# A change to a kernel

A Trainium2 kernel in raw Bass. Each change is traced through the code before it is run; then its result is given, and at the end why.

## The inputs

From the reference program:

~~~python
D_MODEL = 2048
BATCH = 1
SEQ = 256
DEPTH = 1
HEAD_DIM = 128
A_Q_HEADS = 8
A_KV_HEADS = 2
A_WINDOW = 128
A_BLOCK = 128
B_HEADS = 8
GRID_W = 64
B_WIN_R = 8
B_WIN_C = 16
B_QBLK_R = 8
B_QBLK_C = 16
D_FF = 5632
MACARON_W = 0.5
RMS_EPS = 1e-6
NEG_INF = -1e30
A_Q_W = A_Q_HEADS * HEAD_DIM
A_KV_W = A_KV_HEADS * HEAD_DIM
B_W = B_HEADS * HEAD_DIM
IN_PROJ_W = A_Q_W + 2 * A_KV_W + 3 * B_W + 2 * D_MODEL
kernel_name = "hybrid_window_gqa_natten2d_macaron"
_drawn_inputs = setup_inputs
def setup_inputs(seed: int = 0) -> dict:
    key = jax.random.key(seed)
    ks = jax.random.split(key, 20)
    f32 = jnp.float32
    def w(k, shape, fan_in):
        return jax.random.normal(k, shape, f32) * (fan_in ** -0.5)
    def gain(k):
        return 1.0 + 0.05 * jax.random.normal(k, (DEPTH, D_MODEL), f32)
    return {
        "x": jax.random.normal(ks[0], (BATCH, SEQ, D_MODEL), f32),
        "ffn1_pre_g": gain(ks[1]),
        "ffn1_w_in": w(ks[2], (DEPTH, D_MODEL, 2 * D_FF), D_MODEL),
        "ffn1_w_out": w(ks[3], (DEPTH, D_FF, D_MODEL), D_FF),
        "ffn1_post_g": gain(ks[4]),
        "mix_pre_g": gain(ks[5]),
        "w_in": w(ks[6], (DEPTH, D_MODEL, IN_PROJ_W), D_MODEL),
        "b_gate": 0.01 * jax.random.normal(ks[7], (DEPTH, 2 * D_MODEL), f32),
        "sink_a": jax.random.normal(ks[8], (DEPTH, A_Q_HEADS), f32),
        "rpb_b": 0.02 * jax.random.normal(ks[9], (DEPTH, B_HEADS, 2 * B_WIN_R - 1, 2 * B_WIN_C - 1), f32),
        "w_up_a": w(ks[10], (DEPTH, A_Q_W, D_MODEL), A_Q_W),
        "w_up_b": w(ks[11], (DEPTH, B_W, D_MODEL), B_W),
        "w_out": w(ks[12], (DEPTH, D_MODEL, D_MODEL), D_MODEL),
        "mix_post_g": gain(ks[13]),
        "ffn2_pre_g": gain(ks[14]),
        "ffn2_w_in": w(ks[15], (DEPTH, D_MODEL, 2 * D_FF), D_MODEL),
        "ffn2_w_out": w(ks[16], (DEPTH, D_FF, D_MODEL), D_FF),
        "ffn2_post_g": gain(ks[17]),
    }
def setup_inputs(seed=0):
    import zlib
    import numpy as np
    out = dict(_drawn_inputs(seed))
    spreads = {}
    factors = {'b_gate': 8.0, 'rpb_b': 6.602, 'ffn2_post_g': 3.582}
    for name, (base, spread) in spreads.items():
        noise = np.random.default_rng([zlib.crc32(name.encode()), seed]).standard_normal(out[name].shape)
        drawn = base * np.exp(spread * noise) if base else spread * noise
        out[name] = __import__('jax').numpy.asarray(drawn.astype(out[name].dtype))
    for name, factor in factors.items():
        out[name] = (out[name] * factor).astype(out[name].dtype)
    return out
~~~

## The kernel

This version passes the check below. Parts that the changes do not touch are left out, as marked.

~~~python
import concourse.bass as bass
from concourse import mybir
import numpy as np
F32 = mybir.dt.float32
F32R = mybir.dt.float32r
ALU = mybir.AluOpType
ACT = mybir.ActivationFunctionType
AX = mybir.AxisListType
P = 128
SEQ = 256
TT = SEQ // P
D = 2048
DC = D // P
DFF = 5632
FC = DFF // P
NB = 512
QK_BLOCKS = 9
GATE_BLOCKS = 2 * D // NB
A_Q, A_KV, B_H = 8, 2, 8
HD = 128
SCALE = HD ** -0.5
GRID_W, ROWS = 64, SEQ // 64
RPB_C = 31
RPB_USED = 2 * ROWS - 1
PADW = 2 * GRID_W - 1
EPS = 1e-6
RAW = 4
WS = 8
SKEW = 8
UNITS = 24
LATE = 8
XT_PIECES = [(0, 1), (1, 1)] + [(c, 2) for c in range(2, DC, 2)]
RPB_FIRST = 32
RPB_EVERY = 36
WARM = 18
FFN_IN_BLOCKS = 2 * DFF // NB
OUT_BLOCKS = D // NB
C_F1IN = 0
C_F1OUT = C_F1IN + FFN_IN_BLOCKS * DC
C_QKV = C_F1OUT + OUT_BLOCKS * FC
C_GATE = C_QKV + QK_BLOCKS * DC
C_UP = C_GATE + GATE_BLOCKS * DC
C_WOUT = C_UP + OUT_BLOCKS * 2 * A_Q
C_F2IN = C_WOUT + OUT_BLOCKS * DC
C_F2OUT = C_F2IN + FFN_IN_BLOCKS * DC
C_END = C_F2OUT + OUT_BLOCKS * FC
B_F1IN = 0
B_F1OUT = B_F1IN + FFN_IN_BLOCKS
B_QKV = B_F1OUT + OUT_BLOCKS
B_GATE = B_QKV + QK_BLOCKS
B_UP = B_GATE + GATE_BLOCKS
B_WOUT = B_UP + 2 * OUT_BLOCKS
B_F2IN = B_WOUT + OUT_BLOCKS
B_F2OUT = B_F2IN + FFN_IN_BLOCKS
B_END = B_F2OUT + OUT_BLOCKS
M_F1 = 0
M_MIX = FFN_IN_BLOCKS // 2
# ... lines 58 to 60 left out
Z_QK = Z_N1 + 1
Z_MIX = Z_QK + 7
Z_N2 = Z_MIX + OUT_BLOCKS
Z_F2 = Z_N2 + 1
QK_HEADS = [(0, 4), (4, 4), (8, 2), (10, 4), (14, 4), (18, 4), (22, 4)]
SLOPES = [2.0 ** (-8.0 * (i + 1) / A_Q) for i in range(A_Q)]
def freed_before(b):
    return b // 2 * TT
CROSSED = ([(0, c) for c in range(12)] + [(1, c) for c in range(12)] + [(0, c) for c in range(12, DC)]
           + [(1, c) for c in range(12, DC)])
def chunks_through(b):
    if b == B_QKV:
        return C_QKV + DC + SKEW
    if b in (B_WOUT, B_WOUT + 1):
        return C_WOUT + len(CROSSED) - 4 * (B_WOUT + 1 - b)
    for first_b, first_c, chunks in ((B_F2OUT, C_F2OUT, FC), (B_F2IN, C_F2IN, DC), (B_WOUT, C_WOUT, DC), (B_UP, C_UP, 8),
                                     (B_QKV, C_QKV, DC), (B_F1OUT, C_F1OUT, FC), (B_F1IN, C_F1IN, DC)):
        if b >= first_b:
            return first_c + (b - first_b + 1) * chunks
def in_second_ring(c):
    return any(n - WS <= c < n or n + WS <= c < n + 2 * WS for n in (C_QKV, C_F2IN))
def slots_of(c):
    return 2 * WS if any(n - WS <= c < n + 2 * WS for n in (C_QKV, C_F2IN)) else WS
def roots_through(norm, t=0):
    return norm + norm // 2 + 1 + (t if norm % 2 else 0)
def unit_tile(u):
    if u < 2 * SKEW:
        return u % SKEW, range(u // SKEW, u // SKEW + 1)
    return u - SKEW, range(TT)
def layer_kernel(nc, x, ffn1_pre_g, ffn1_w_in, ffn1_w_out, ffn1_post_g, mix_pre_g, w_in, b_gate,
                 sink_a, rpb_b, w_up_a, w_up_b, w_out, mix_post_g, ffn2_pre_g, ffn2_w_in,
                 ffn2_w_out, ffn2_post_g, alibi_dist, natten_mask, x_turned, pre_gains, out):
    from contextlib import ExitStack
    ctx = ExitStack()
    with ctx:
        at = [((nc.sbuf_base + 31) // 32) * 32]
        def place(name, shape, dt, offset=None):
            size = int(np.prod(shape[1:])) * 4
            if offset is None:
                size = -(-size // 32) * 32
                offset = at[0]
                at[0] += size
            return nc.alloc_sbuf_tensor_at(name, shape, dt, offset=offset), offset
        h, _ = place("h", [P, TT, D], F32)
        XH, _ = place("XH", [P, DC, SEQ], F32R)
        XL, o_xl = place("XL", [P, DC, SEQ], F32R)
        MH, o_m = place("MH", [P, FC, SEQ], F32R)
        ML, _ = place("ML", [P, FC, SEQ], F32R)
        raw, _ = place("raw", [P, RAW, 2, NB], F32)
        WH, _ = place("WH", [P, WS, NB], F32R)
        WL, _ = place("WL", [P, WS, NB], F32R)
        tmp, o_tmp = place("tmp", [P, TT, NB], F32)
        YL, o_yl = place("YL", [P, 8, 2, SEQ], F32R)
        ident, _ = place("ident", [P, P], F32)
        gainT, _ = place("gainT", [P, 3 * DC], F32)
        sink, _ = place("sink", [P, A_Q], F32)
        ssq, _ = place("ssq", [P, 6, TT, OUT_BLOCKS], F32)
        ms, _ = place("ms", [P, 6, TT], F32)
        rstd, _ = place("rstd", [P, 6, TT], F32)
        neghalf, _ = place("neghalf", [P, TT], F32)
        smax, _ = place("smax", [P, 16, TT], F32)
        nmax, _ = place("nmax", [P, 16, TT], F32)
        psum_, _ = place("psum_", [P, 16, TT], F32)
        esink, _ = place("esink", [P, 16, TT], F32)
        rinv, _ = place("rinv", [P, 16, TT], F32)
        fg, _ = place("fg", [P, TT, D], F32, o_yl)
        gp_ffn, _ = place("gp_ffn", [P, D], F32, o_xl)
        o = o_m
        QT, _ = place("QT", [P, 26, SEQ], F32, o); o += 26 * SEQ * 4
        V, _ = place("V", [P, TT, 10 * HD], F32, o); o += TT * 10 * HD * 4
        o_gates = o
        gates, _ = place("gates", [P, TT, 2 * D], F32, o); o += TT * 2 * D * 4
        biasB, _ = place("biasB", [P, B_H, TT, SEQ], F32, o)
        YH, _ = place("YH", [P, 8, 2, SEQ], F32R, o); o += 8 * 2 * SEQ * 4
        distA, _ = place("distA", [P, TT, SEQ], F32, o); o += TT * SEQ * 4
        o_mask = o
        maskB, _ = place("maskB", [P, TT, SEQ], F32, o); o += TT * SEQ * 4
        assert o == o_m + 2 * FC * SEQ * 4
        gp_mix, _ = place("gp_mix", [P, D], F32, o_gates)
        EH, _ = place("EH", [P, WS, NB], F32R, o_m)
        EL, _ = place("EL", [P, WS, NB], F32R, o_m + FC * SEQ * 4)
        prob = [place("prob_b", [P, TT, SEQ], F32)[0],
                place("prob_a", [P, TT, SEQ], F32, o_mask)[0]]
        Zprob, _ = place("Zprob", [P, 4 * TT * SEQ // 2], F32, o_tmp)
        Yprob = [place("Yprob0", [P, 4, TT * SEQ // 2], F32, o_yl + 12288)[0],
                 place("Yprob1", [P, 4, TT * SEQ // 2], F32, o_m)[0]]
        pscr = nc.dram_tensor("turned_probs", [P * 2 * TT * SEQ], F32)
        rpad, _ = place("rpad", [B_H * RPB_USED, PADW], F32, o_yl)
        xT, _ = place("xT", [P, DC, SEQ], F32, o_yl)
        Z, _ = place("Z", [P, TT, NB], F32, o_yl + 4096)
        Y, _ = place("Y", [P, TT, NB], F32, o_yl + 8192)
        Z2, _ = place("Z2", [P, TT, NB], F32, o_yl + 12288)
        Y2, _ = place("Y2", [P, TT, NB], F32, o_yl)
        Zmix, _ = place("Zmix", [P, TT, NB], F32, o_m)
        Ymix, _ = place("Ymix", [P, TT, NB], F32, o_m + 4096)
        zscr = nc.dram_tensor("turned_blocks", [TT * P * NB], F32)
        zscr2 = nc.dram_tensor("turned_blocks2", [TT * P * NB], F32)
        rscr = nc.dram_tensor("rpb_padded", [B_H * RPB_USED * GRID_W * PADW], F32)
        acc = ctx.enter_context(nc.psum_tensor("acc", [P, 4, NB], F32))
        tp = ctx.enter_context(nc.psum_tensor("tp", [P, 4, NB], F32))
        def weight_hi(c):
            return (EH if in_second_ring(c) else WH)[:, c % WS, :]
        def weight_lo(c):
            return (EL if in_second_ring(c) else WL)[:, c % WS, :]
        def turned(u):
            return tp[:, u % 4, 0:len(unit_tile(u)[1]) * P]
        def unit_of(x, u):
            c, tiles = unit_tile(u)
            return x[:, c, tiles[0] * P:(tiles[-1] + 1) * P]
        def prob_turned(n, kt):
            return Yprob[n // 8][:, :, :].rearrange("p i (n t k s) -> p n k t i s", n=2, t=TT, k=TT)[:, n % 2, kt, :, :, :]
        def y_bank(n):
            return tp[:, 2 - n % 2, 0:SEQ]
        def by_tile(x):
            return x.rearrange("p (t i s) -> p t i s", t=TT, i=4)
        def late_turned(a):
            return (Y, Y2)[a // 4][:, :, :].rearrange("p t (i a s) -> p a t i s", i=4, a=4)[:, a % 4, :, :, :]
        def sem(name):
            return ctx.enter_context(nc.semaphore(name))
        xT_landed = [sem(f"xT_landed{i}") for i in range(len(XT_PIECES))]
        x_landed = [sem(f"x_landed{i}") for i in range(OUT_BLOCKS)]
        even_landed = [sem(f"even_landed{i}") for i in range(2)]
        second_turned, second_stored, second_landed = map(sem, ["second_turned", "second_stored", "second_landed"])
        raw_landed = [sem(f"raw_landed{i}") for i in range(RAW)]
        gain_landed, sink_landed, post_gain_landed, gate_bias_landed, masks_landed = map(
            sem, ["gain_landed", "sink_landed", "post_gain_landed", "gate_bias_landed", "masks_landed"])
        rpb_landed = [sem(f"rpb_landed{i}") for i in range(B_H)]
        ident_ready, consts_ready, gain_ready, bias_ready = map(
            sem, ["ident_ready", "consts_ready", "gain_ready", "bias_ready"])
        pad_zeroed, pad_landed, pad_stored = map(sem, ["pad_zeroed", "pad_landed", "pad_stored"])
        hi_ready, lo_ready, chunk_done = sem("hi_ready"), sem("lo_ready"), sem("chunk_done")
        half_done = sem("half_done")
        acc_freed = [sem("acc_freed0"), sem("acc_freed1")]
        h_ready, xt_turned, xt_hi, xt_lo = map(sem, ["h_ready", "xt_turned", "xt_hi", "xt_lo"])
        squares_ready, ms_ready, rstd_ready = map(sem, ["squares_ready", "ms_ready", "rstd_ready"])
        m_ready, mt_hi, mt_lo = map(sem, ["m_ready", "mt_hi", "mt_lo"])
        blocks_turned, blocks_stored, blocks_landed = map(sem, ["blocks_turned", "blocks_stored", "blocks_landed"])
        qt_act, qt_dve = map(sem, ["qt_act", "qt_dve"])
        scores_done, logits_ready, nmax_ready, exp_ready, prob_ready = map(
            sem, ["scores_done", "logits_ready", "nmax_ready", "exp_ready", "prob_ready"])
        probs_turned, probs_stored, probs_landed, y_done, y_hi, y_lo = map(
            sem, ["probs_turned", "probs_stored", "probs_landed", "y_done", "y_hi", "y_lo"])
        sig_ready = sem("sig_ready")
        dve_step = sem("dve_step")
        stored = sem("stored")
        W1I, W1O, WIN, WOUT = ffn1_w_in, ffn1_w_out, w_in, w_out
        W2I, W2O, UPA, UPB = ffn2_w_in, ffn2_w_out, w_up_a, w_up_b
        x_tiles = x.rearrange("b (t p) d -> p (b t) d", p=P)
        out_tiles = out.rearrange("b (t p) d -> p (b t) d", p=P)
        block = ctx.enter_context(nc.Block())
        @block.sync
        def _(sp):
            def store_blocks(z, units, di):
                sp.wait_ge(blocks_turned, TT * units + TT * di)
                sp.dma_start(zscr[:].rearrange("(t p f) -> p t f", t=TT, p=P), z[:, :, :]).then_inc(blocks_stored, 16)
            def fetch_blocks(y, units, di):
                sp.wait_ge(blocks_stored, 16 * units + 16 * di)
                for j in range(4):
                    src = bass.AP(zscr, j * P, [[NB, 32], [32 * NB, TT * 4], [1, P]])
                    sp.dma_start(y[32 * j:32 * j + 32, :, :].rearrange("p t (i f) -> p (t i) f", i=4), src).then_inc(blocks_landed, 16)
            def store_probs(g):
                sp.wait_ge(probs_turned, 2 * (g + 1))
                if g:
                    sp.wait_ge(probs_landed, 64 * g)
                sp.dma_start(pscr[:].rearrange("(p f) -> p f", p=P), Zprob[:, :]).then_inc(probs_stored, 16)
            def fetch_probs(g):
                sp.wait_ge(probs_stored, 16 * (g + 1))
                if g:
                    sp.wait_ge(y_done, 2 * g)
                row = 2 * TT * SEQ
                for j in range(4):
                    src = bass.AP(pscr, j * row // 4, [[row, 32], [32 * row, 4], [1, row // 4]])
                    sp.dma_start(Yprob[g // 4][32 * j:32 * j + 32, :, :], src).then_inc(probs_landed, 16)
            def load(chunk, weights, first, chunks, block, more=0, units=None, di=0, at=0, z=Z, y=Y, gap=4):
                for k in range(0, chunks, 2):
                    if units is not None and k == at:
                        store_blocks(z, units, di)
                    if units is not None and k == at + gap:
                        fetch_blocks(y, units, di)
                    piece = (chunk + k) // 2
                    if piece >= RAW:
                        sp.wait_ge(lo_ready, 2 * (piece - RAW) + 2 + more)
                    src = weights[bass.ds(block, 1), first + k:first + k + 2, :, :].rearrange("b c p n -> p (b c) n")
                    sp.dma_start(raw[:, piece % RAW, :, :], src).then_inc(raw_landed[piece % RAW], 16)
            def store_second(n):
                sp.wait_ge(second_turned, TT * n)
                sp.dma_start(zscr2[:].rearrange("(t p f) -> p t f", t=TT, p=P), Z2[:, :, :]).then_inc(second_stored, 16)
            def fetch_second(n):
                sp.wait_ge(second_stored, 16 * n)
                for j in range(4):
                    src = bass.AP(zscr2, j * P, [[NB, 32], [32 * NB, TT * 4], [1, P]])
                    sp.dma_start(Y2[32 * j:32 * j + 32, :, :].rearrange("p t (i f) -> p (t i) f", i=4), src).then_inc(second_landed, 16)
            def enter(n, c0, weights, other, units):
                load(c0, weights, 0, SKEW, 0)
                load(c0 + SKEW, weights, 0, SKEW, other)
                load(c0 + DC, weights, SKEW, 2, 0)
                store_blocks(Z, units, 0)
                load(c0 + DC + 2, weights, SKEW + 2, 2, 0)
                store_second(n)
                fetch_blocks(Y, units, 0)
                fetch_second(n)
                load(c0 + DC + 4, weights, SKEW + 4, 4, 0)
                load(c0 + DC + SKEW, weights, SKEW, SKEW, other)
            def ffn(c_in, c_out, wi, wo, z0, begun=0):
                if begun:
# ... lines 266 to 269 left out
                load(c_in + 2 * DC, wi, 0, DC, 1)
                with sp.Fori(1, last) as i:
                    load(c_in + DC, wi, 0, DC, i + DFF // NB, i * (2 * DC), z0, i)
                    load(c_in + 2 * DC, wi, 0, DC, i + 1, i * (2 * DC))
# ... lines 274 to 279 left out
            def load_xT(i):
                c, k = XT_PIECES[i]
                sp.dma_start(xT[:, c:c + k, :], x_turned[c // 2, :, 0:k, :]).then_inc(xT_landed[i], 16)
            def load_chunk(c):
                done = raw_landed[c // 2] if c % 2 else even_landed[c // 2]
                sp.dma_start(raw[:, c // 2, c % 2, :], W1I[0, c, :, :]).then_inc(done, 16)
            load_xT(0)
            load_chunk(0)
# ... lines 288 to 299 left out
            for j in range(2):
                sp.dma_start(h[:, :, j * NB:(j + 1) * NB], x_tiles[:, :, j * NB:(j + 1) * NB]).then_inc(x_landed[j], 16)
                load(C_F1IN + 12 + 2 * j, W1I, 12 + 2 * j, 2, 0)
            for j in range(2, 4):
                sp.dma_start(h[:, :, j * NB:(j + 1) * NB], x_tiles[:, :, j * NB:(j + 1) * NB]).then_inc(x_landed[j], 16)
                load(C_F1IN + DC + 2 * j - 4, W1I, 2 * j - 4, 2, DFF // NB)
            ffn(C_F1IN, C_F1OUT, W1I, W1O, Z_F1, DC + 4)
# ... lines 307 to 340 left out
            for t in range(TT):
                for j in range(OUT_BLOCKS):
                    sp.wait_ge(h_ready, (2 * TT + t) * OUT_BLOCKS + j + 1)
                    sp.dma_start(out_tiles[:, t, j * NB:(j + 1) * NB], h[:, t, j * NB:(j + 1) * NB]).then_inc(stored, 16)
            sp.wait_ge(stored, 16 * TT * OUT_BLOCKS)
        @block.gpsimd
        def _(pool):
# ... lines 348 to 351 left out
            def inverse_root(n):
                pool.wait_ge(consts_ready, 1)
                pool.wait_ge(ms_ready, roots_through(n))
                pool.tensor_tensor(rstd[:, n, :], ms[:, n, :], neghalf[:, :], ALU.pow).then_inc(rstd_ready, 1)
            def inverse_root_of(n, t):
                pool.wait_ge(ms_ready, roots_through(n, t))
                pool.tensor_tensor(rstd[:, n, t:t + 1], ms[:, n, t:t + 1], neghalf[:, t:t + 1], ALU.pow).then_inc(rstd_ready, 1)
# ... lines 359 to 367 left out
            for hd in range(B_H):
                pool.wait_ge(chunk_done, RPB_FIRST + hd * RPB_EVERY)
                rows = slice(hd * RPB_USED, (hd + 1) * RPB_USED)
                pool.dma_start(rscr[:].rearrange("(a c b) -> a c b", c=GRID_W, b=PADW)[rows],
                               rpad[rows, :].unsqueeze(1).broadcast_to([RPB_USED, GRID_W, PADW])).then_inc(pad_stored, 16)
            pool.wait_ge(pad_stored, 16 * B_H)
            pool.wait_ge(chunk_done, C_F1OUT)
            pool.dma_start(gp_ffn[:, :], ffn1_post_g.broadcast_to([P, D])).then_inc(post_gain_landed, 16)
            for t in range(TT):
                inverse_root_of(1, t)
            pool.wait_ge(chunk_done, C_QKV)
            pool.dma_start(distA[:, :, :], alibi_dist.rearrange("(t p) k -> p t k", p=P)).then_inc(masks_landed, 16)
            pool.dma_start(maskB[:, :, :], natten_mask.rearrange("(t p) k -> p t k", p=P)).then_inc(masks_landed, 16)
            inverse_root(2)
            for hd in range(B_H):
                for r in range(ROWS):
                    pool.wait_ge(chunk_done, C_QKV + hd * DC + 12 + 4 * r)
                    half = slice((r % 2) * GRID_W, (r % 2 + 1) * GRID_W)
                    first = (hd * RPB_USED + ROWS - 1 - r) * GRID_W * PADW + GRID_W - 1
                    src = bass.AP(rscr, first, [[PADW - 1, GRID_W], [GRID_W * PADW, ROWS], [1, GRID_W]])
                    dst = biasB[half, hd, r // 2, :].rearrange("p (a b) -> p a b", a=ROWS)
                    pool.dma_start(dst, src).then_inc(rpb_landed[hd], 16)
            for b in range(GATE_BLOCKS):
                pool.wait_ge(chunk_done, C_GATE + b * DC + 2)
                if b:
                    pool.wait_ge(gate_bias_landed, 16 * TT * b)
                cols = slice(b * NB, (b + 1) * NB)
                for t in range(TT):
                    pool.dma_start(gates[:, t, cols], b_gate[:, cols].broadcast_to([P, NB])).then_inc(gate_bias_landed, 16)
            pool.wait_ge(m_ready, TT * OUT_BLOCKS)
            pool.dma_start(gp_mix[:, :], mix_post_g.broadcast_to([P, D])).then_inc(post_gain_landed, 16)
            for t in range(TT):
                inverse_root_of(3, t)
            inverse_root(4)
            pool.wait_ge(chunk_done, C_F2OUT)
            pool.dma_start(gp_ffn[:, :], ffn2_post_g.broadcast_to([P, D])).then_inc(post_gain_landed, 16)
            for t in range(TT):
                inverse_root_of(5, t)
        @block.scalar
        def _(act):
            def split_hi(c, more=0):
                if c in (0, 2):
                    act.wait_ge(even_landed[c // 2], 16)
                elif c % 2 == 0 or c in (1, 3):
                    act.wait_ge(raw_landed[c // 2 % RAW], 16 * (c // 2 // RAW + 1) + more * (16 // (2 * RAW)))
                if c >= WS:
                    act.wait_ge(chunk_done, c - slots_of(c) + 1 + more)
                act.activation(weight_hi(c), raw[:, c // 2 % RAW, c % 2, :], ACT.Copy).then_inc(hi_ready, 1)
            def first_hi(c):
                for i, (first, _) in enumerate(XT_PIECES):
                    if c == first:
                        act.wait_ge(xT_landed[i], 16)
                act.activation(XH[:, c, :], xT[:, c, :], ACT.Copy, scale=gainT[:, c:c + 1]).then_inc(xt_hi, 1)
            def normed_hi(n, u):
                c = unit_tile(u)[0]
                act.wait_ge(xt_turned, (UNITS - LATE) * (n - 1) + u + 1)
                act.activation(unit_of(XH, u), turned(u), ACT.Copy,
                               scale=gainT[:, n * DC + c:n * DC + c + 1]).then_inc(xt_hi, 1)
            def late_hi(n, a):
                c = DC - LATE + a
                if a < 4:
                    act.wait_ge(blocks_landed, 64 * ((Z_N1 if n == 1 else Z_N2) + 1))
                else:
                    act.wait_ge(second_landed, 64 * n)
                act.activation(by_tile(XH[:, c, :]), late_turned(a), ACT.Copy,
                               scale=gainT[:, n * DC + c:n * DC + c + 1]).then_inc(xt_hi, 1)
            def squares_before(norm, j, t):
                count = TT * OUT_BLOCKS * norm + TT * j + t
                if count >= TT:
                    act.wait_ge(squares_ready, count - TT + 1)
            def h_square(n, j, t):
                if n:
                    act.wait_ge(h_ready, OUT_BLOCKS * (TT * (n - 1) + t) + j + 1)
                else:
                    act.wait_ge(x_landed[j], 16)
                squares_before(2 * n, j, t)
                act.activation(tmp[:, t, :], h[:, t, j * NB:(j + 1) * NB], ACT.Square,
                               accum_out=ssq[:, 2 * n, t, j:j + 1]).then_inc(squares_ready, 1)
            def silu_gate(b, norm, z_before=None, di=0, more=0):
                act.wait_ge(chunk_done, chunks_through(b) + 2 * DC * di + more)
                act.wait_ge(rstd_ready, roots_through(norm))
                if z_before is not None:
                    act.wait_ge(blocks_turned, TT * z_before + TT * di)
                for t in range(TT):
                    act.activation(tmp[:, t, :], acc[:, 2 * (b % 2) + t, :], ACT.Silu,
                                   scale=rstd[:, norm, t:t + 1]).then_inc(acc_freed[b % 2], 1)
            def fetched_hi(y, z, dst, first, di=0):
                act.wait_ge(blocks_landed, 64 * (z + 1) + 64 * di)
                for t in range(TT):
                    act.activation(dst[:, bass.ds(first, 4), t * P:(t + 1) * P].rearrange("p a (i s) -> p a i s", i=4),
                                   y[:, t, :].rearrange("p (i a s) -> p a i s", i=4, a=4), ACT.Copy).then_inc(mt_hi, 1)
            def out_squares(b, norm, j):
                act.wait_ge(chunk_done, chunks_through(b))
                for t in range(TT):
                    squares_before(norm, j, t)
                    act.activation(tmp[:, t, :], acc[:, 2 * (b % 2) + t, :], ACT.Square,
                                   accum_out=ssq[:, norm, t, j:j + 1]).then_inc(squares_ready, 1)
            def half_squares(b, norm, t):
                if t == 0:
                    act.wait_ge(half_done, norm // 2 + 1)
                else:
                    act.wait_ge(chunk_done, chunks_through(b))
                squares_before(norm, OUT_BLOCKS - 1, t)
                act.activation(tmp[:, t, :], acc[:, 2 * (b % 2) + t, :], ACT.Square,
                               accum_out=ssq[:, norm, t, OUT_BLOCKS - 1:OUT_BLOCKS]).then_inc(squares_ready, 1)
# ... lines 473 to 502 left out
            def ffn(c_in, c_out, b_in, b_out, z0, norm, n):
# ... lines 504 to 535 left out
                for b in range(OUT_BLOCKS):
                    for c in range(FC):
# ... lines 538 to 540 left out
                        if b and c == 8:
                            out_squares(b_out + b - 1, norm + 1, b - 1)
            def copy_qt(q, first, k):
                act.wait_ge(blocks_landed, 64 * (Z_QK + q + 1))
                act.activation(QT[:, first:first + k, 0:P].rearrange("p a (i s) -> p a i s", i=4),
                               Y[:, 0, :].rearrange("p (i a s) -> p a i s", i=4, a=4)[:, 0:k, :, :], ACT.Copy).then_inc(qt_act, 1)
            def exps(n, hd, a_head):
                act.wait_ge(nmax_ready, n + 1)
                if a_head:
                    act.activation(esink[:, n, :], nmax[:, n, :], ACT.Exp, bias=sink[:, hd:hd + 1]).then_inc(exp_ready, 1)
                for t in range(TT):
                    act.activation(prob[n % 2][:, t, :], prob[n % 2][:, t, :], ACT.Exp, bias=nmax[:, n, t:t + 1],
                                   accum_out=psum_[:, n, t:t + 1]).then_inc(exp_ready, 1)
            def split_y_hi(n, hd, a):
                act.wait_ge(y_done, n + 1)
                act.activation(YH[:, hd, a, :], y_bank(n), ACT.Copy).then_inc(y_hi, 1)
            def sigmoids(u):
                for side in range(2):
                    b = B_GATE + side * OUT_BLOCKS + u
                    act.wait_ge(acc_freed[b % 2], freed_before(b) + TT)
                    for t in range(TT):
                        g = gates[:, t, side * D + u * NB:side * D + (u + 1) * NB]
                        act.activation(g, g, ACT.Sigmoid).then_inc(sig_ready, 1)
            act.dma_start(gainT[:, :], pre_gains).then_inc(gain_landed, 16)
            act.dma_start(xT[:, 1, :], x_turned[0, :, 1, :]).then_inc(xT_landed[1], 16)
            act.wait_ge(ident_ready, 2)
            act.activation(neghalf[:, :], ident[:, 0:TT], ACT.Copy, scale=0.0, bias=-0.5).then_inc(consts_ready, 1)
            act.wait_ge(gain_landed, 16)
            ffn(C_F1IN, C_F1OUT, B_F1IN, B_F1OUT, Z_F1, 0, 0)
# ... lines 570 to 596 left out
            for k in range(len(CROSSED)):
                split_hi(C_WOUT + k)
                if k == 5:
                    fetched_hi(Ymix, Z_N2 - 2, XH, 8)
                if k == 18:
                    fetched_hi(Ymix, Z_N2 - 1, XH, 12)
            for b in range(2, OUT_BLOCKS):
                for c in range(DC):
                    split_hi(C_WOUT + b * DC + c)
                    if b == 2 and c == 4:
                        out_squares(B_WOUT, 3, 0)
                    if c == 8:
                        out_squares(B_WOUT + b - 1, 3, b - 1)
            enter(2, C_F2IN, B_F2IN - 1)
            ffn(C_F2IN, C_F2OUT, B_F2IN, B_F2OUT, Z_F2, 4, 2)
            for t in range(TT):
                half_squares(B_END - 1, 5, t)
        @block.vector
        def _(dve):
            steps = [0]
            def done(ins):
                steps[0] += 1
                ins.then_inc(dve_step, 1)
                dve.wait_ge(dve_step, steps[0])
            def split_lo(c, more=0):
                dve.wait_ge(hi_ready, c + 1 + more)
                dve.tensor_tensor(weight_lo(c), raw[:, c // 2 % RAW, c % 2, :],
                                  weight_hi(c).bitcast(F32), ALU.subtract).then_inc(lo_ready, 1)
            def first_lo(c):
                dve.wait_ge(xt_hi, c + 1)
                dve.scalar_tensor_tensor(out=XL[:, c, :], in0=xT[:, c, :], scalar=gainT[:, c:c + 1],
                                         in1=XH[:, c, :].bitcast(F32), op0=ALU.mult, op1=ALU.subtract).then_inc(xt_lo, 1)
            def normed_lo(n, u):
                c = unit_tile(u)[0]
                dve.wait_ge(xt_hi, DC + UNITS * (n - 1) + u + 1)
                dve.scalar_tensor_tensor(out=unit_of(XL, u), in0=turned(u),
                                         scalar=gainT[:, n * DC + c:n * DC + c + 1], in1=unit_of(XH, u).bitcast(F32),
                                         op0=ALU.mult, op1=ALU.subtract).then_inc(xt_lo, 1)
            def turn_late(n, t, z, first, turned_sem):
                dve.wait_ge(h_ready, OUT_BLOCKS * TT * n)
                dve.transpose(z[:, t, :].rearrange("p (j a s) -> p a j s", j=4, a=4),
                              h[:, t, first:first + NB].rearrange("p (a j s) -> p a j s", a=4, j=4)).then_inc(turned_sem, 1)
            def late_lo(n, a):
                c = DC - LATE + a
                dve.wait_ge(xt_hi, DC + UNITS * (n - 1) + UNITS - LATE + a + 1)
                dve.scalar_tensor_tensor(out=by_tile(XL[:, c, :]), in0=late_turned(a),
                                         scalar=gainT[:, n * DC + c:n * DC + c + 1], in1=by_tile(XH[:, c, :].bitcast(F32)),
                                         op0=ALU.mult, op1=ALU.subtract).then_inc(xt_lo, 1)
            def mean_square(norm):
                done(dve.reduce_sum(ms[:, norm, :], ssq[:, norm, :, :], AX.X))
                dve.tensor_scalar(ms[:, norm, :], ms[:, norm, :], 1.0 / D, EPS, ALU.mult, ALU.add).then_inc(ms_ready, 1)
            def mean_square_of(norm, t):
                dve.wait_ge(squares_ready, TT * OUT_BLOCKS * norm + TT * (OUT_BLOCKS - 1) + t + 1)
                done(dve.reduce_sum(ms[:, norm, t:t + 1], ssq[:, norm, t, :], AX.X))
                dve.tensor_scalar(ms[:, norm, t:t + 1], ms[:, norm, t:t + 1], 1.0 / D, EPS, ALU.mult, ALU.add).then_inc(ms_ready, 1)
            def gate_times_up(b, norm, di=0):
                dve.wait_ge(chunk_done, chunks_through(b) + 2 * DC * di)
                dve.wait_ge(acc_freed[(b - 1) % 2], freed_before(b - 1) + TT + 2 * di)
                dve.wait_ge(rstd_ready, roots_through(norm))
                for t in range(TT):
                    dve.scalar_tensor_tensor(out=tmp[:, t, :], in0=acc[:, 2 * (b % 2) + t, :],
                                             scalar=rstd[:, norm, t:t + 1], in1=tmp[:, t, :],
                                             op0=ALU.mult, op1=ALU.mult).then_inc(acc_freed[b % 2], 1)
                dve.wait_ge(acc_freed[b % 2], freed_before(b) + TT + 2 * di)
                turn_blocks(Z)
            def turn_blocks(z):
                for t in range(TT):
                    dve.transpose(z[:, t, :].rearrange("p (j a s) -> p a j s", j=4, a=4),
                                  tmp[:, t, :].rearrange("p (a j s) -> p a j s", a=4, j=4)).then_inc(blocks_turned, 1)
            def fetched_lo(y, j, hi, lo, first, di=0):
                for t in range(TT):
                    dve.wait_ge(mt_hi, TT * j + t + 1 + TT * di)
                    dve.tensor_tensor(lo[:, bass.ds(first, 4), t * P:(t + 1) * P].rearrange("p a (i s) -> p a i s", i=4),
                                      y[:, t, :].rearrange("p (i a s) -> p a i s", i=4, a=4),
                                      hi[:, bass.ds(first, 4), t * P:(t + 1) * P].bitcast(F32).rearrange("p a (i s) -> p a i s", i=4),
                                      ALU.subtract).then_inc(mt_lo, 1)
            def times_post_gain(b, n, j, gp, weight, t):
                dve.wait_ge(post_gain_landed, 16 * (n + 1))
                dve.wait_ge(squares_ready, TT * OUT_BLOCKS * (2 * n + 1) + TT * j + t + 1)
                dve.scalar_tensor_tensor(out=fg[:, t, j * NB:(j + 1) * NB], in0=acc[:, 2 * (b % 2) + t, :],
                                         scalar=weight, in1=gp[:, j * NB:(j + 1) * NB],
                                         op0=ALU.mult, op1=ALU.mult).then_inc(acc_freed[b % 2], 1)
            def block_times_post_gain(b, n, j, gp, weight):
                dve.wait_ge(chunk_done, chunks_through(b))
                for t in range(TT):
                    times_post_gain(b, n, j, gp, weight, t)
            def half_times_post_gain(b, n, gp, weight, t):
                if t == 0:
                    dve.wait_ge(half_done, n + 1)
                else:
                    dve.wait_ge(chunk_done, chunks_through(b))
                times_post_gain(b, n, OUT_BLOCKS - 1, gp, weight, t)
            def scaled(b_last, n, t):
                dve.wait_ge(acc_freed[(b_last - 1) % 2], freed_before(b_last - 1) + TT)
                dve.wait_ge(acc_freed[b_last % 2], freed_before(b_last) + t + 1)
                dve.wait_ge(rstd_ready, roots_through(2 * n + 1, t))
            def update_h(n, t, j):
                cols = slice(j * NB, (j + 1) * NB)
                dve.scalar_tensor_tensor(out=h[:, t, cols], in0=fg[:, t, cols],
                                         scalar=rstd[:, 2 * n + 1, t:t + 1], in1=h[:, t, cols],
                                         op0=ALU.mult, op1=ALU.add).then_inc(h_ready, 1)
            def enter(n, chunk, b_last, gp, weight):
                for c in range(WS):
# ... lines 700 to 779 left out
            def read_qkv(q):
                b = B_QKV + q
                dve.wait_ge(chunk_done, chunks_through(b))
                if q == 0:
                    dve.wait_ge(rstd_ready, roots_through(2))
# ... lines 785 to 800 left out
            def mask_bias(hd):
                dve.wait_ge(masks_landed, 32)
                dve.wait_ge(rpb_landed[hd], 16 * ROWS)
                dve.tensor_tensor(biasB[:, hd, :, :], biasB[:, hd, :, :], maskB[:, :, :], ALU.add).then_inc(bias_ready, 1)
            def copy_qt(q, first, k):
                dve.wait_ge(blocks_landed, 64 * (Z_QK + q + 1))
                dve.tensor_copy(QT[:, first:first + k, P:2 * P].rearrange("p a (i s) -> p a i s", i=4),
                                Y[:, 1, :].rearrange("p (i a s) -> p a i s", i=4, a=4)[:, 0:k, :, :]).then_inc(qt_dve, 1)
            def read_gate(g):
                b = B_GATE + g
                dve.wait_ge(chunk_done, chunks_through(b))
                dve.wait_ge(gate_bias_landed, 16 * TT * (g + 1))
                for t in range(TT):
                    o = gates[:, t, g * NB:(g + 1) * NB]
                    dve.scalar_tensor_tensor(out=o, in0=acc[:, 2 * (b % 2) + t, :], scalar=rstd[:, 2, t:t + 1], in1=o,
                                             op0=ALU.mult, op1=ALU.add).then_inc(acc_freed[b % 2], 1)
            def logits(n, hd, a_head):
                dve.wait_ge(scores_done, n + 1)
# ... lines 819 to 821 left out
                if a_head:
                    dve.scalar_tensor_tensor(out=prob[n % 2][:, :, :], in0=distA[:, :, :], scalar=-SLOPES[hd], in1=s,
                                             op0=ALU.mult, op1=ALU.add).then_inc(logits_ready, 1)
                else:
                    dve.tensor_tensor(prob[n % 2][:, :, :], s, biasB[:, hd, :, :], ALU.add).then_inc(logits_ready, 1)
                dve.wait_ge(logits_ready, n + 1)
                done(dve.reduce_max(smax[:, n, :], prob[n % 2][:, :, :], AX.X))
# ... lines 829 to 832 left out
            def probabilities(n, hd, a_head):
                dve.wait_ge(exp_ready, 5 * hd + (5 if a_head else 2))
                if a_head:
                    done(dve.tensor_tensor(psum_[:, n, :], psum_[:, n, :], esink[:, n, :], ALU.add))
                done(dve.reciprocal(rinv[:, n, :], psum_[:, n, :]))
                for t in range(TT):
                    dve.tensor_scalar(prob[n % 2][:, t, :], prob[n % 2][:, t, :], rinv[:, n, t:t + 1], None, ALU.mult).then_inc(prob_ready, 1)
            def turn_probs(g):
                dve.wait_ge(prob_ready, 2 * TT * (g + 1))
                if g:
                    dve.wait_ge(probs_stored, 16 * g)
                z = Zprob[:, :].rearrange("p (j n m s) -> p n m j s", j=4, n=2, m=2 * TT)
                for n in range(2):
                    dve.transpose(z[:, n, :, :, :], prob[n][:, :, :].rearrange("p t (k j s) -> p (t k) j s", k=TT, j=4)).then_inc(probs_turned, 1)
            def split_y_lo(n, hd, a):
                dve.wait_ge(y_hi, n + 1)
                dve.tensor_tensor(YL[:, hd, a, :], y_bank(n), YH[:, hd, a, :].bitcast(F32),
                                  ALU.subtract).then_inc(y_lo, 1)
            def mix_a(u):
                b = B_UP + 2 * u
                dve.wait_ge(chunk_done, chunks_through(b))
                dve.wait_ge(sig_ready, 2 * TT * (u + 1))
                for t in range(TT):
                    dve.tensor_tensor(tmp[:, t, :], acc[:, 2 * (b % 2) + t, :], gates[:, t, u * NB:(u + 1) * NB],
                                      ALU.mult).then_inc(acc_freed[b % 2], 1)
            def mix_b(u):
                b = B_UP + 2 * u + 1
                dve.wait_ge(chunk_done, chunks_through(b))
                for t in range(TT):
                    g = gates[:, t, D + u * NB:D + (u + 1) * NB]
# ... lines 863 to 865 left out
                for t in range(TT):
                    g = gates[:, t, D + u * NB:D + (u + 1) * NB]
                    dve.tensor_tensor(tmp[:, t, :], tmp[:, t, :], g, ALU.add).then_inc(m_ready, 1)
                dve.wait_ge(m_ready, TT * (u + 1))
                turn_blocks(Zmix)
# ... lines 871 to 921 left out
            for k in range(len(CROSSED)):
                split_lo(C_WOUT + k)
                if k == 1:
                    mix_a(OUT_BLOCKS - 1)
# ... lines 926 to 931 left out
            for b in range(2, OUT_BLOCKS):
                for c in range(DC):
                    split_lo(C_WOUT + b * DC + c)
                    if b == 2 and c == 4:
                        block_times_post_gain(B_WOUT, 1, 0, gp_mix, 1.0)
                    if c == 8:
                        block_times_post_gain(B_WOUT + b - 1, 1, b - 1, gp_mix, 1.0)
            enter(2, C_F2IN, B_F2IN - 1, gp_mix, 1.0)
            ffn(C_F2IN, C_F2OUT, B_F2IN, B_F2OUT, M_F2, 4, 2)
            for t in range(TT):
                mean_square_of(5, t)
                half_times_post_gain(B_END - 1, 2, gp_ffn, 0.5, t)
                scaled(B_END - 1, 2, t)
                for j in range(OUT_BLOCKS):
                    update_h(2, t, j)
        @block.tensor
        def _(pe):
            def half(c, b, t, hi, lo, first, last):
                a, tok = acc[:, 2 * (b % 2) + t, :], slice(t * P, (t + 1) * P)
                pe.matmul(a, hi[:, tok], weight_hi(c), start=first, stop=False)
                pe.matmul(a, hi[:, tok], weight_lo(c), start=False, stop=False)
                return pe.matmul(a, lo[:, tok], weight_hi(c), start=False, stop=last)
            def chunk(c, b, hi, lo, first, last, more=0):
                pe.wait_ge(lo_ready, c + 1 + more)
                for t in range(TT):
                    mm = half(c, b, t, hi, lo, first, last)
                mm.then_inc(chunk_done, 1)
            def skewed_block(c0, b, chunks, hi, lo, n):
                acc_free(b)
                for c in range(chunks - SKEW):
                    chunk(c0 + c, b, hi[:, c, :], lo[:, c, :], c == 0, False)
                for c in range(chunks - SKEW, chunks):
                    pe.wait_ge(lo_ready, c0 + c + 1)
                    mm = half(c0 + c, b, 0, hi[:, c, :], lo[:, c, :], c == 0, c == chunks - 1)
                mm.then_inc(half_done, 1)
                for c in range(chunks - SKEW, chunks):
                    if n and c == chunks - 1:
                        for u in range(4):
                            turn_h(n, u)
                    half(c0 + c, b, 1, hi[:, c, :], lo[:, c, :], c == 0, c == chunks - 1).then_inc(chunk_done, 1)
            def acc_free(b, di=0):
                if freed_before(b):
                    pe.wait_ge(acc_freed[b % 2], freed_before(b) + 2 * di)
            def turn_h(n, u):
                c, tiles = unit_tile(u)
                pe.wait_ge(h_ready, OUT_BLOCKS * (TT * (n - 1) + tiles[-1]) + c // 4 + 1)
                if u >= 4:
                    pe.wait_ge(xt_lo, DC + UNITS * (n - 1) + u - 3)
                for k, t in enumerate(tiles):
                    tr = pe.transpose(tp[:, u % 4, k * P:(k + 1) * P], h[:, t, c * P:(c + 1) * P], ident[:, :])
                tr.then_inc(xt_turned, 1)
            def first_block(c0, b):
                acc_free(b)
                pe.wait_ge(xt_hi, 1)
                pe.wait_ge(hi_ready, 1)
                for t in range(TT):
                    pe.matmul(acc[:, t, :], XH[:, 0, t * P:(t + 1) * P], weight_hi(c0), start=True, stop=False)
                pe.wait_ge(xt_lo, 1)
                for t in range(TT):
                    pe.matmul(acc[:, t, :], XL[:, 0, t * P:(t + 1) * P], weight_hi(c0), start=False, stop=False)
                pe.wait_ge(lo_ready, 1)
                for t in range(TT):
                    mm = pe.matmul(acc[:, t, :], XH[:, 0, t * P:(t + 1) * P], weight_lo(c0), start=False, stop=False)
                mm.then_inc(chunk_done, 1)
                for c in range(1, DC):
                    pe.wait_ge(xt_lo, c + 1)
                    chunk(c0 + c, b, XH[:, c, :], XL[:, c, :], c == 0, c == DC - 1)
            def enter(n, c0, b):
                units = DC + UNITS * (n - 1)
                acc_free(b)
                for c in range(SKEW):
                    pe.wait_ge(xt_lo, units + c + 1)
                    pe.wait_ge(lo_ready, c0 + c + 1)
                    half(c0 + c, b, 0, XH[:, c, :], XL[:, c, :], c == 0, False)
                    if c % 2:
                        turn_h(n, c + 3)
                        turn_h(n, c + 4)
                for c in range(SKEW):
                    pe.wait_ge(xt_lo, units + SKEW + c + 1)
                    half(c0 + c, b, 1, XH[:, c, :], XL[:, c, :], c == 0, False).then_inc(chunk_done, 1)
                    if c % 2 and SKEW + c + 4 < UNITS - LATE:
                        turn_h(n, SKEW + c + 3)
# ... lines 1014 to 1052 left out
            def scores(n, qi, ki, bank):
                if n == 0:
                    pe.wait_ge(qt_act, len(QK_HEADS))
                    pe.wait_ge(qt_dve, len(QK_HEADS))
                if n >= 2:
                    pe.wait_ge(logits_ready, n - 1)
                for t in range(TT):
                    mm = pe.matmul(tp[:, bank, t * SEQ:(t + 1) * SEQ], QT[:, qi, t * P:(t + 1) * P], QT[:, ki, :],
                                   start=True, stop=True)
                mm.then_inc(scores_done, 1)
            def weighted_values(n, v0):
                if n == 0:
                    for b in (B_GATE - 2, B_GATE - 1):
                        pe.wait_ge(acc_freed[b % 2], freed_before(b) + TT)
                pe.wait_ge(probs_landed, 64 * (n // 2 + 1))
                if n >= 2:
                    pe.wait_ge(y_lo, n - 1)
                for kt in range(TT):
                    mm = pe.matmul(y_bank(n), V[:, kt, v0:v0 + HD], prob_turned(n, kt), start=kt == 0, stop=kt == TT - 1)
                mm.then_inc(y_done, 1)
            def both_values(g):
                weighted_values(2 * g, (A_KV + g) * HD)
                weighted_values(2 * g + 1, g // 4 * HD)
# ... lines 1076 to 1122 left out
INPUTS = ["x", "ffn1_pre_g", "ffn1_w_in", "ffn1_w_out", "ffn1_post_g", "mix_pre_g", "w_in", "b_gate", "sink_a",
          "rpb_b", "w_up_a", "w_up_b", "w_out", "mix_post_g", "ffn2_pre_g", "ffn2_w_in", "ffn2_w_out", "ffn2_post_g"]
def window_constants():
    t = np.arange(SEQ)
    dist = np.abs(t[:, None] - t[None, :]).astype(np.float32)
    dist[dist > 128] = 1e33
    col = t % GRID_W
    start = np.clip(col - 8, 0, GRID_W - 16)
    inside = (col[None, :] >= start[:, None]) & (col[None, :] < start[:, None] + 16)
    return dist, np.where(inside, 0.0, -1e30).astype(np.float32)
def kernel(**inputs):
# ... lines 1134 to 1147 left out
    args = [nc.dram_tensor(n, a.shape, mybir.dt.from_np(a.dtype), kind="ExternalInput").ap() for n, a in arrays.items()]
    out = nc.dram_tensor("out_h", (1, SEQ, D), F32, kind="ExternalOutput").ap()
# ... lines 1150 to 1153 left out
~~~

## The check

Each version is built for the chip and then run in the instruction-level simulator with its race detector on. The run must end, and the outputs must be finite and agree with the reference within bounds. A version can fail by a data race, a semaphore race, a deadlock, NaN or inf, wrong values, a read of memory that it has not written, or a refusal by the build. The simulator fills memory that was never written with NaN and refuses most reads of bytes that still belong to an earlier tile. The race detector takes semaphore waits and drains, with what follows from them, as order. Queue order serves between TensorE's matmuls and transposes, except in the row-tile case below; on another engine it does not order a compute instruction's write after an earlier compute instruction's read, whatever the distance. It also counts as data races, when nothing orders them, two engines on one PSUM bank and 32-partition quadrant, reads included; two matmuls from different row tiles of one tiling mode into one bank and quadrant; and two Pool instructions in which different Q7 cores both read or both write the same 16 partitions, the cores being counted from each operand's start partition. A wait on an engine's compute instruction covers its earlier compute instructions. Most reads of SBUF or PSUM bytes last written under another tensor's name are refused, padding included.

## Change 1, to the kernel above

~~~diff
--- before.py
+++ after.py
@@ -83,6 +83,10 @@
     return 2 * WS if any(n - WS <= c < n + 2 * WS for n in (C_QKV, C_F2IN)) else WS
 def roots_through(norm, t=0):
     return norm + norm // 2 + 1 + (t if norm % 2 else 0)
+def added(c):
+    return C_UP <= c < C_WOUT and c % 4 == 3
+def adds_before(c):
+    return sum(added(k) for k in range(C_UP, c))
 def unit_tile(u):
     if u < 2 * SKEW:
         return u % SKEW, range(u // SKEW, u // SKEW + 1)
@@ -108,7 +112,7 @@
         ML, _ = place("ML", [P, FC, SEQ], F32R)
         raw, _ = place("raw", [P, RAW, 2, NB], F32)
         WH, _ = place("WH", [P, WS, NB], F32R)
-        WL, _ = place("WL", [P, WS, NB], F32R)
+        WL, o_wl = place("WL", [P, WS, NB], F32R)
         tmp, o_tmp = place("tmp", [P, TT, NB], F32)
         YL, o_yl = place("YL", [P, 8, 2, SEQ], F32R)
         ident, _ = place("ident", [P, P], F32)
@@ -123,6 +127,9 @@
         psum_, _ = place("psum_", [P, 16, TT], F32)
         esink, _ = place("esink", [P, 16, TT], F32)
         rinv, _ = place("rinv", [P, 16, TT], F32)
+        NH, _ = place("NH", [P, 2, NB], F32R, o_m + 20480)
+        WLraw, _ = place("WLraw", [P, WS, NB], F32, o_wl)
+        sparebyte, _ = place("sparebyte", [P, 1], F32)
         fg, _ = place("fg", [P, TT, D], F32, o_yl)
         gp_ffn, _ = place("gp_ffn", [P, D], F32, o_xl)
         o = o_m
@@ -201,6 +208,8 @@
         probs_turned, probs_stored, probs_landed, y_done, y_hi, y_lo = map(
             sem, ["probs_turned", "probs_stored", "probs_landed", "y_done", "y_hi", "y_lo"])
         sig_ready = sem("sig_ready")
+        added_landed = [sem("added_landed0"), sem("added_landed1")]
+        negated, low_added = sem("negated"), [sem("low_added0"), sem("low_added1")]
         dve_step = sem("dve_step")
         stored = sem("stored")
         W1I, W1O, WIN, WOUT = ffn1_w_in, ffn1_w_out, w_in, w_out
@@ -240,6 +249,14 @@
                     piece = (chunk + k) // 2
                     if piece >= RAW:
                         sp.wait_ge(lo_ready, 2 * (piece - RAW) + 2 + more)
+                    if added(chunk + k + 1):
+                        src = weights[bass.ds(block, 1), first + k:first + k + 1, :, :].rearrange("b c p n -> p (b c) n")
+                        sp.dma_start(raw[:, piece % RAW, 0:1, :], src).then_inc(raw_landed[piece % RAW], 16)
+                        c = chunk + k + 1
+                        sp.wait_ge(chunk_done, c - WS + 1)
+                        src = weights[bass.ds(block, 1), first + k + 1:first + k + 2, :, :].rearrange("b c p n -> p (b c) n")
+                        sp.dma_start(WLraw[:, c % WS:c % WS + 1, :], src).then_inc(added_landed[adds_before(c) % 2], 16)
+                        continue
                     src = weights[bass.ds(block, 1), first + k:first + k + 2, :, :].rearrange("b c p n -> p (b c) n")
                     sp.dma_start(raw[:, piece % RAW, :, :], src).then_inc(raw_landed[piece % RAW], 16)
             def store_second(n):
@@ -394,6 +411,11 @@
                 cols = slice(b * NB, (b + 1) * NB)
                 for t in range(TT):
                     pool.dma_start(gates[:, t, cols], b_gate[:, cols].broadcast_to([P, NB])).then_inc(gate_bias_landed, 16)
+            for k in range(adds_before(C_WOUT)):
+                c = C_UP + 4 * k + 3
+                pool.wait_ge(negated, k + 1)
+                pool.wait_ge(hi_ready, c + 1)
+                pool.dma_start(WL[:, c % WS, :], NH[:, k % 2, :].bitcast(F32), accum_op=ALU.add).then_inc(low_added[k % 2], 16)
             pool.wait_ge(m_ready, TT * OUT_BLOCKS)
             pool.dma_start(gp_mix[:, :], mix_post_g.broadcast_to([P, D])).then_inc(post_gain_landed, 16)
             for t in range(TT):
@@ -412,6 +434,14 @@
                     act.wait_ge(raw_landed[c // 2 % RAW], 16 * (c // 2 // RAW + 1) + more * (16 // (2 * RAW)))
                 if c >= WS:
                     act.wait_ge(chunk_done, c - slots_of(c) + 1 + more)
+                if added(c):
+                    k = adds_before(c)
+                    act.wait_ge(added_landed[k % 2], 16 * (k // 2 + 1))
+                    if k >= 2:
+                        act.wait_ge(low_added[k % 2], 16 * (k // 2))
+                    act.activation(NH[:, k % 2, :], WLraw[:, c % WS, :], ACT.Copy, scale=-1.0).then_inc(negated, 1)
+                    act.activation(weight_hi(c), WLraw[:, c % WS, :], ACT.Copy).then_inc(hi_ready, 1)
+                    return
                 act.activation(weight_hi(c), raw[:, c // 2 % RAW, c % 2, :], ACT.Copy).then_inc(hi_ready, 1)
             def first_hi(c):
                 for i, (first, _) in enumerate(XT_PIECES):
@@ -620,6 +650,9 @@
                 dve.wait_ge(dve_step, steps[0])
             def split_lo(c, more=0):
                 dve.wait_ge(hi_ready, c + 1 + more)
+                if added(c):
+                    dve.memset(sparebyte[:, :], 0.0).then_inc(lo_ready, 1)
+                    return
                 dve.tensor_tensor(weight_lo(c), raw[:, c // 2 % RAW, c % 2, :],
                                   weight_hi(c).bitcast(F32), ALU.subtract).then_inc(lo_ready, 1)
             def first_lo(c):
@@ -953,6 +986,9 @@
                 return pe.matmul(a, lo[:, tok], weight_hi(c), start=False, stop=last)
             def chunk(c, b, hi, lo, first, last, more=0):
                 pe.wait_ge(lo_ready, c + 1 + more)
+                if added(c):
+                    k = adds_before(c)
+                    pe.wait_ge(low_added[k % 2], 16 * (k // 2 + 1))
                 for t in range(TT):
                     mm = half(c, b, t, hi, lo, first, last)
                 mm.then_inc(chunk_done, 1)
~~~

### Trace

1. The diff, hunk by hunk.
- `added(c)` is true for c in C_UP..C_WOUT-1 with c % 4 == 3; `adds_before` counts them.
- WL's offset is kept as `o_wl`.
- New tensors are NH (two slots, o_m + 20480), WLraw (on top of WL) and `sparebyte` ([P, 1], fresh space).
- New semaphores are `added_landed[2]`, `negated` and `low_added[2]`.
- SP `load` splits a pair: the even chunk goes to raw and the odd one to WLraw.
- Pool gains a loop of accumulating DMAs NH -> WL.
- ACT `split_hi` writes NH = -w and weight_hi = w, both from WLraw.
- DVE `split_lo` replaces the subtraction by a memset of `sparebyte` that increments `lo_ready`.
- PE `chunk` waits for `low_added`.

2. Constants. C_F1OUT = 352, C_QKV = 528, C_GATE = 672, C_UP = 800, C_WOUT = 864, C_F2IN = 928. Added chunks are 803, 807, ..., 863, sixteen in all, k = 0..15. The Pool formula `C_UP + 4 * k + 3` gives the same list. `in_second_ring` is false for all of them, so weight_lo is WL, in slots 3 and 7.

3. Space. The large tensors h, XH, XL, raw, WH, WL and YL take 7 * 16384 = 114688, and MH + ML take 90112. Then tmp 4096, ident 512, gainT 192, sink 32, ssq 192, ms 64, rstd 64, neghalf 32, five statistics 640, prob_b 2048. The total is 212672, and 212704 with sparebyte's 32. The Trainium skill's SBUF page gives about 208 KiB usable, 212992 bytes, so 288 remain before any nonzero base. The base is not printed. It fits unless the base takes nearly all of that.

4. Can SP overwrite WL while it is read? For c = 803 SP waits `chunk_done` >= 796, so chunk 795, the last reader of slot 3, is finished. For 835 it waits 828, and for 863 it waits 856. Those chunks waited for their DVE or Pool writes too. The slot is free each time.

5. Does the raw ring still count correctly? Piece 401 (802, 803) gives one +16 on raw_landed[1], from the even half alone, as before. The odd half is not read by the new branch. Reuse waits for `lo_ready` 2 * (piece - 4) + 2, which the memset still feeds. The count per chunk is unchanged.

6. ACT and Pool. For k = 0 ACT waits added_landed[0] >= 16, and for k = 2 it waits 32 there plus low_added[0] >= 16. At k = 15 it waits added_landed[1] >= 128 and low_added[1] >= 112. Two DMAs could share one semaphore, but the load of c + 8 waits until chunk c is done, and Pool's k + 2 waits for a `negated` that followed low_added of k. Pool waits for `negated` k + 1 and `hi_ready` c + 1, so both ACT reads of WLraw and the NH write precede the add. The value is w + (-hi) = lo. These orders hold.

7. Is the add a legal DMA? The Trainium skill's DMA page allows accumulate and cast only from GpSimd, which is the issuer here. The accumulate also reads its destination. Those bytes were last written as WLraw and are named WL in the add. If the simulator counts that destination read under the check's naming rule, it is refused; the printed lines do not show how the accumulate is modelled. This remains a possible failure.

8. NH's bytes o_m + 20480..24575 are QT rows 20..23. The last score reads and ACT's order against them lie in left-out lines, which cannot be settled. Zmix and Ymix end at 8192, EH at 16384, and V starts at 26624. MH reuses rows 20..23 only in the second FFN, after PE's last `low_added` waits.

9. Deadlock by the new SP wait? SP at 803 needs chunk 795, whose own load is earlier. Whether PE needs a `fetch_probs` placed after that load is in left-out lines. For Pool, the gate-bias loop ends on chunk_done 786 and the `m_ready` wait follows the adds. No cycle appears in what is printed.

10. PE. `chunk` waits low_added[k % 2] >= 16 * (k // 2 + 1): 16 for 803, 128 for 863. Whether UP uses `chunk` is left out; its counts fit.

11. `sparebyte`. The same four bytes per partition are written by memsets for 803, 807, 811, and so on. What orders the second after the first? DVE between them waits `hi_ready` 805, 806, 807, 808. hi_ready 808 comes from ACT, which waited chunk_done 800 and added_landed[1] >= 16; SP issued that load after chunk_done 800. Chunk 799 needed only lo_ready 800, and the memset of 803 raises lo_ready to 804. The raw load of piece 403 waits lo_ready 2 * (403 - 4) + 2 = 800. None reaches 804.

12. Could another DVE wait cover it? `mix_a(0)` waits for chunk_done 808, which cannot come before memset 807. `read_gate(7)` waits 800. DVE never waits on `lo_ready` here. A middle pair, 831 and 835, is bounded likewise: hi_ready 836 rests on chunk_done 828, lo_ready 828, while 832 would be needed. The first pair is therefore unordered by waits.

13. Does queue order on VectorE serve for write after write? The check grants queue order between TensorE instructions and otherwise takes waits and drains. The passing code is informative: `squares_before` makes ACT wait on its own `squares_ready` to count - TT + 1, exactly the previous write of the same tmp[:, t, :], which nobody reads. That wait orders only write after write on one engine. The memsets have no equivalent. The Trainium skill's Vector page adds that the DRAIN is a start gap and not a visibility fence.

14. Weighing. The unordered memsets on `sparebyte` occur from 803 and 807 on, on every schedule, and count as a data race. The destination read under WL's name in step 7 would come slightly earlier if modelled. The hidden QT ordering is less likely. The arithmetic itself appears right, so wrong values are not expected. The forecast is a data race on `sparebyte`.

Verdict before the run: it fails with a data race (chance of passing: 23 in 100).

### Result

The version read memory that it had not written, or went out of bounds.

~~~text
RuntimeError: Attempt to read data for sbuf tensor WL_56 (id: 13) accessed memory that's potentially conflicting with
  - WLraw_72 (line 107, 
~~~

## Trying a fix

Step 7 named this fault: the accumulate into `WL[:, c % WS, :]` reads its destination as WL_56 (id: 13), while SP wrote those bytes as WLraw_72. Line 107 belongs to WLraw_72, and the message is cut after it. Steps 11 to 13 leave the `sparebyte` memsets as a second fault.

~~~diff
--- before.py
+++ after.py
@@ -113,5 +113,5 @@
         raw, _ = place("raw", [P, RAW, 2, NB], F32)
         WH, _ = place("WH", [P, WS, NB], F32R)
-        WL, o_wl = place("WL", [P, WS, NB], F32R)
+        WL, _ = place("WL", [P, WS, NB], F32R)
         tmp, o_tmp = place("tmp", [P, TT, NB], F32)
         YL, o_yl = place("YL", [P, 8, 2, SEQ], F32R)
@@ -129,5 +129,4 @@
         rinv, _ = place("rinv", [P, 16, TT], F32)
         NH, _ = place("NH", [P, 2, NB], F32R, o_m + 20480)
-        WLraw, _ = place("WLraw", [P, WS, NB], F32, o_wl)
         sparebyte, _ = place("sparebyte", [P, 1], F32)
         fg, _ = place("fg", [P, TT, D], F32, o_yl)
@@ -256,5 +255,5 @@
                         sp.wait_ge(chunk_done, c - WS + 1)
                         src = weights[bass.ds(block, 1), first + k + 1:first + k + 2, :, :].rearrange("b c p n -> p (b c) n")
-                        sp.dma_start(WLraw[:, c % WS:c % WS + 1, :], src).then_inc(added_landed[adds_before(c) % 2], 16)
+                        sp.dma_start(WL[:, c % WS:c % WS + 1, :].bitcast(F32), src).then_inc(added_landed[adds_before(c) % 2], 16)
                         continue
                     src = weights[bass.ds(block, 1), first + k:first + k + 2, :, :].rearrange("b c p n -> p (b c) n")
@@ -440,6 +439,6 @@
                     if k >= 2:
                         act.wait_ge(low_added[k % 2], 16 * (k // 2))
-                    act.activation(NH[:, k % 2, :], WLraw[:, c % WS, :], ACT.Copy, scale=-1.0).then_inc(negated, 1)
-                    act.activation(weight_hi(c), WLraw[:, c % WS, :], ACT.Copy).then_inc(hi_ready, 1)
+                    act.activation(NH[:, k % 2, :], WL[:, c % WS, :].bitcast(F32), ACT.Copy, scale=-1.0).then_inc(negated, 1)
+                    act.activation(weight_hi(c), WL[:, c % WS, :].bitcast(F32), ACT.Copy).then_inc(hi_ready, 1)
                     return
                 act.activation(weight_hi(c), raw[:, c // 2 % RAW, c % 2, :], ACT.Copy).then_inc(hi_ready, 1)
@@ -652,4 +651,5 @@
                 dve.wait_ge(hi_ready, c + 1 + more)
                 if added(c):
+                    dve.wait_ge(lo_ready, c)
                     dve.memset(sparebyte[:, :], 0.0).then_inc(lo_ready, 1)
                     return
~~~

SP, ACT, Pool and PE now all name the bytes WL, and the float32 view keeps the SP load free of a cast. Before the memset of chunk c exactly c increments of `lo_ready` are due, all from earlier VectorE work, so the new wait orders the memsets and cannot block. No space is added. What remains is NH over rows of QT, whose order rests on left-out lines, and whether the accumulate into float32r gives the expected low part. Chance of passing: 77 in 100.

The patched version was refused by the build.

~~~text
DOES NOT COMPILE: [INTERNAL_ERROR] [NCC_INLA001] Unhandled exception with message: === BIR verification failed ===
Reason: Instruction output is consumed by FP32r matmult I-7788 but is not rounded to FP32r
Instruction: I-918
Opcode: DMACopy
Instruction Source: (DMACopy: I-918)Source Kernel "kernel:"File "kernel.py",line 257
Output index: 0
Argument AP:
Access Pattern: [[4096,128],[1,512]]
Offset: 1536
Memory Location: {WL_56}@SB<0,188544>(128x16384)#Internal DebugInfo: <WL_56||[128, 8, 512]>
~~~

### A second try, on top of the first

The run shows that the first cause was right but its patch fell short: the build refuses what the renaming produced. I-918, a DMACopy at line 257, writes WL_56 at offset 1536, which is slot 3, so it is SP's load of unrounded float32. FP32r matmult I-7788 consumes that location, and this load's output is not rounded to FP32r. This load through a float32 view of WL can therefore not stay. The sum can be reversed: ACT writes -w rounded, which is -hi, into WL, and Pool accumulates the float32 w from `raw`, giving the same low part. All names then match and `NH` with its rows of QT goes. A repair must also keep `raw` until that DMA has read it, since the memset's `lo_ready` does not cover it; SP's reuse therefore waits for `low_added`.

~~~diff
--- before.py
+++ after.py
@@ -128,5 +128,4 @@
         esink, _ = place("esink", [P, 16, TT], F32)
         rinv, _ = place("rinv", [P, 16, TT], F32)
-        NH, _ = place("NH", [P, 2, NB], F32R, o_m + 20480)
         sparebyte, _ = place("sparebyte", [P, 1], F32)
         fg, _ = place("fg", [P, TT, D], F32, o_yl)
@@ -208,5 +207,4 @@
             sem, ["probs_turned", "probs_stored", "probs_landed", "y_done", "y_hi", "y_lo"])
         sig_ready = sem("sig_ready")
-        added_landed = [sem("added_landed0"), sem("added_landed1")]
         negated, low_added = sem("negated"), [sem("low_added0"), sem("low_added1")]
         dve_step = sem("dve_step")
@@ -249,12 +247,7 @@
                     if piece >= RAW:
                         sp.wait_ge(lo_ready, 2 * (piece - RAW) + 2 + more)
-                    if added(chunk + k + 1):
-                        src = weights[bass.ds(block, 1), first + k:first + k + 1, :, :].rearrange("b c p n -> p (b c) n")
-                        sp.dma_start(raw[:, piece % RAW, 0:1, :], src).then_inc(raw_landed[piece % RAW], 16)
-                        c = chunk + k + 1
-                        sp.wait_ge(chunk_done, c - WS + 1)
-                        src = weights[bass.ds(block, 1), first + k + 1:first + k + 2, :, :].rearrange("b c p n -> p (b c) n")
-                        sp.dma_start(WL[:, c % WS:c % WS + 1, :].bitcast(F32), src).then_inc(added_landed[adds_before(c) % 2], 16)
-                        continue
+                    freed = 2 * (piece - RAW) + 1
+                    if added(freed):
+                        sp.wait_ge(low_added[adds_before(freed) % 2], 16 * (adds_before(freed) // 2 + 1))
                     src = weights[bass.ds(block, 1), first + k:first + k + 2, :, :].rearrange("b c p n -> p (b c) n")
                     sp.dma_start(raw[:, piece % RAW, :, :], src).then_inc(raw_landed[piece % RAW], 16)
@@ -415,5 +408,5 @@
                 pool.wait_ge(negated, k + 1)
                 pool.wait_ge(hi_ready, c + 1)
-                pool.dma_start(WL[:, c % WS, :], NH[:, k % 2, :].bitcast(F32), accum_op=ALU.add).then_inc(low_added[k % 2], 16)
+                pool.dma_start(WL[:, c % WS, :], raw[:, c // 2 % RAW, c % 2, :], accum_op=ALU.add).then_inc(low_added[k % 2], 16)
             pool.wait_ge(m_ready, TT * OUT_BLOCKS)
             pool.dma_start(gp_mix[:, :], mix_post_g.broadcast_to([P, D])).then_inc(post_gain_landed, 16)
@@ -435,11 +428,5 @@
                     act.wait_ge(chunk_done, c - slots_of(c) + 1 + more)
                 if added(c):
-                    k = adds_before(c)
-                    act.wait_ge(added_landed[k % 2], 16 * (k // 2 + 1))
-                    if k >= 2:
-                        act.wait_ge(low_added[k % 2], 16 * (k // 2))
-                    act.activation(NH[:, k % 2, :], WL[:, c % WS, :].bitcast(F32), ACT.Copy, scale=-1.0).then_inc(negated, 1)
-                    act.activation(weight_hi(c), WL[:, c % WS, :].bitcast(F32), ACT.Copy).then_inc(hi_ready, 1)
-                    return
+                    act.activation(weight_lo(c), raw[:, c // 2 % RAW, c % 2, :], ACT.Copy, scale=-1.0).then_inc(negated, 1)
                 act.activation(weight_hi(c), raw[:, c // 2 % RAW, c % 2, :], ACT.Copy).then_inc(hi_ready, 1)
             def first_hi(c):
~~~

WL now takes rounded writes only, from ACT, VectorE and the accumulate, which keeps its float32r destination. ACT writes the slot after `chunk_done` c - 7. For 803 to 863, SP's reuse eight chunks later waits 16 to 128 on `low_added`, and the next increment of each semaphore follows that load. No space is added. Risks are a left-out load that bypasses `load`, and a verifier that refuses the accumulating DMA as unrounded, which the last message does not exclude. Chance of passing: 70 in 100.

The patched version passed the check.

The run bears out the reversed sum and its waits. "The run shows that the first cause was right" is too strong: that run ended in the build, before any simulation. The patch cures the fault, not tried on a chip. It gives up SP's load into the `WL` slot, with `NH`, and `raw` reuse now waits for Pool. The `sparebyte` wait was never tested alone; a column per memset would need no wait.

## Why change 1 failed

The naming rule of the check decides this, together with the Trainium skill's DMA page: an accumulate reads its destination and writes it later, so the destination counts as a read. The message as printed does not name the reading instruction; by the waits, the add is the first access under the name `WL` to a slot that SP has written as `WLraw`. Before the change, VectorE's subtraction wrote every low part through `weight_lo(c)`, and the readers used that same name.

By the code a chip would not be harmed by this: landing, `added_landed`, `negated` and `hi_ready`, then the add are ordered, and w + (-hi) is the wanted low part. Only the checker objects to the name. Whether anything else in the version would hurt a chip was not run.

The trace in hindsight. Step 7 found the right read and then left it open: "the printed lines do not show how the accumulate is modelled". The DMA page and the check's naming rule settle it together. Step 14 even put this read earlier in time, yet ranked the `sparebyte` race first.

Steps 11 and 12 counted the waits correctly: nothing printed reaches `lo_ready` 804 before the memset of 807. Step 12's "therefore unordered by waits" still rests on left-out VectorE lines: a wait there on VectorE's own later work, as in `done`, would cover the earlier memset too. Steps 13 and 14 then made a certain race of it by inference from `squares_before`. The stated check speaks of a write after an earlier read on one engine, and the failing run stopped before settling write after write. The patched version puts a wait between the memsets, so its pass does not show whether they would have failed without one.

To carry over. When a change aliases a second tensor name onto a buffer and then accumulates into it by DMA, treat the destination as a read and check under which name those bytes were last written.
